# A change to a kernel

A Trainium2 kernel in Tile for eight cores. Each change is traced through the code before it is run; then its result is given, and at the end why.

## The inputs

From the reference program:

~~~python
D_MODEL = 2048
BATCH = 1
SEQ = 256
DEPTH = 1
CHUNK = 64
MEM_LEN = 256
FOX_HEADS = 8
FOX_HEAD_DIM = 128
FOX_WIDTH = FOX_HEADS * FOX_HEAD_DIM
LRU_WIDTH = 1024
LRU_BLOCKS = 8
LRU_BLOCK_DIM = LRU_WIDTH // LRU_BLOCKS
LRU_CONV = 4
LRU_C = 8.0
MEM_HEADS = 4
MEM_HEAD_DIM = 256
MEM_WIDTH = MEM_HEADS * MEM_HEAD_DIM
N_BRANCH = 3
BRANCH_WIDTH = 1024
FFN_HIDDEN = 5632
FFN_CONV = 3
Q_BLOCK = 128
EPS = 1e-6
IN_COLS = 3 * FOX_WIDTH + FOX_HEADS + 2 * LRU_WIDTH + MEM_WIDTH + N_BRANCH * D_MODEL
kernel_name = 'fox_rglru_mem_gated_hybrid'
~~~

The reference program's inputs, by name, type and shape, before any split over the cores:

~~~text
x: bfloat16 [1, 256, 2048]
mem: bfloat16 [1, 256, 2048]
g_mix: bfloat16 [1, 2048]
w_in: bfloat16 [1, 2048, 12296]
b_f: bfloat16 [1, 8]
g_q_fox: bfloat16 [1, 128]
g_k_fox: bfloat16 [1, 128]
w_lru_conv: bfloat16 [1, 4, 1024]
b_lru_conv: bfloat16 [1, 1024]
w_rg_a: bfloat16 [1, 8, 128, 128]
b_rg_a: bfloat16 [1, 8, 128]
w_rg_x: bfloat16 [1, 8, 128, 128]
b_rg_x: bfloat16 [1, 8, 128]
lru_lambda: bfloat16 [1, 1024]
g_mem: bfloat16 [1, 2048]
w_mem_kv: bfloat16 [1, 2048, 2048]
g_q_mem: bfloat16 [1, 256]
g_k_mem: bfloat16 [1, 256]
b_gate: bfloat16 [1, 3, 2048]
w_branch: bfloat16 [1, 3, 1024, 2048]
w_out: bfloat16 [1, 2048, 2048]
g_ffn: bfloat16 [1, 2048]
w_ffn_up: bfloat16 [1, 2048, 11264]
w_ffn_conv: bfloat16 [1, 3, 11264]
b_ffn_conv: bfloat16 [1, 11264]
w_ffn_down: bfloat16 [1, 5632, 2048]
~~~

## The kernel

This version passes the check below.

~~~python
import concourse.bass as bass
from concourse import mybir
from concourse.libnrt import logical_to_physical_core_id
BF = mybir.dt.bfloat16
F32 = mybir.dt.float32
ACT = mybir.ActivationFunctionType
OP = mybir.AluOpType
AX = mybir.AxisListType
EPS = 1e-6
ALL = ("core_a", "core_b", "hbm")
def input_shard_spec():
    return {
        "mem": (None, ALL, None),
        "w_lru_conv": (None, None, ALL),
        "b_lru_conv": (None, ALL),
        "w_rg_a": (None, ALL, None, None),
        "b_rg_a": (None, ALL, None),
        "w_rg_x": (None, ALL, None, None),
        "b_rg_x": (None, ALL, None),
        "lru_lambda": (None, ALL),
        "b_gate": (None, None, ALL),
        "w_branch": (None, None, None, ALL),
        "w_out": (None, None, ALL),
        "g_ffn": (None, ALL),
        "w_ffn_down": (None, None, ALL),
    }
def _phys(arm, r):
    base = arm.logical - arm.logical % 8
    return logical_to_physical_core_id(base + r, arm.node_id_4) % 8
def kernel(tc, ins, outs):
    nc = tc.nc
    out = outs[0]
    V, S, G = nc.vector, nc.scalar, nc.gpsimd
    NOSYNC = mybir.DependencyInfo(mybir.DependencyClass.NoSync, mybir.DependencyReason.DATA)
    class InOrder:
        prev = None
        def _put(self, i):
            if self.prev is not None:
                tc.add_manual_dep(i.ins, self.prev.ins.name, NOSYNC, reason="order")
            self.prev = i
            return i
        def matmul(self, *a, **k):
            return self._put(nc.tensor.matmul(*a, **k))
        def transpose(self, *a, **k):
            return self._put(nc.tensor.transpose(*a, **k))
    T = InOrder()
    pid = nc.sync.partition_id()
    w_in = ins["w_in"]
    from contextlib import ExitStack
    with ExitStack() as es:
        P = es.enter_context(tc.sbuf_pool(name="P", bufs=1))
        W = es.enter_context(tc.sbuf_pool(name="W", bufs=2))
        PS = es.enter_context(tc.psum_pool(name="PS", bufs=4))
        def mmt(name, w=512):
            return PS.tile([128, w], F32, name=name, tag="mm", bufs=4)
        def smt(name, w=512, dt=F32):
            return PS.tile([128, w], dt, name=name, tag="sm", bufs=2)
        def tpt(name, w=512):
            return PS.tile([128, w], BF, name=name, tag="tp", bufs=2)
        phases = {}
        SETS = ["natural_log_exp_and_others", "gelu_apprx_tanh_and_others"]
        def act(ph, *a, **k):
            if ph not in phases:
                ld = S.preload_act_table_set(SETS[(ph + 1) % 2])
                for i in phases.get(ph - 1, [None])[1:]:
                    tc.add_manual_dep(ld.ins, i.ins.name, NOSYNC, reason="table")
                phases[ph] = [ld]
            i = S.activation(*a, **k)
            tc.add_manual_dep(i.ins, phases[ph][0].ins.name, NOSYNC, reason="table")
            phases[ph].append(i)
            return i
        WF = P.tile([128, 8, 16], BF, name="WF")
        MEMT = P.tile([128, 8, 16, 32], BF, name="MEMT")
        QK = P.tile([128, 2, 256], F32, name="QK")
        VL = P.tile([128, 2, 256], F32, name="VL")
        LG = P.tile([128, 256], F32, name="LG")
        MQ = P.tile([128, 2, 128], F32, name="MQ")
        KV = P.tile([128, 2, 2, 256], F32, name="KV")
        EF = P.tile([128, 8, 256], BF, name="EF")
        EL = P.tile([128, 8, 256], BF, name="EL")
        EM = P.tile([128, 8, 2, 128], BF, name="EM")
        EMG = [P.tile([128, 8, 2, 128], BF, name=f"EMG{c}") for c in range(2)]
        EX = [P.tile([128, 8, 2, 128], BF, name=f"EX{c}") for c in range(2)]
        SSA = P.tile([8, 256], F32, name="SSA")
        shared = [WF, MEMT, QK, VL, LG, MQ, KV, EF, EL, EM, *EMG, *EX, SSA]
        mview = MEMT[:].rearrange("p r k t -> p (r k t)").rearrange("p (h r f) -> p h r f", h=2, r=8)
        EH = [mview[:, 0], mview[:, 1], EM[:].rearrange("p r d q -> p r (d q)"), *[e[:].rearrange("p r c q -> p r (c q)") for e in EMG]]
        EHM = EF[0:64]
        OUT = [e[:].rearrange("p r c q -> p r (c q)") for e in EX]
        ident = P.tile([128, 128], BF, name="ident")
        id32 = P.tile([128, 128], F32, name="id32")
        ones = P.tile([128, 128], BF, name="ones")
        ones32 = P.tile([128, 128], F32, name="ones32")
        tri = W.tile([128, 256], F32, name="tri", tag="t32", bufs=8)
        msk = P.tile([128, 128], F32, name="msk")
        b4 = P.tile([128, 128], F32, name="b4")
        cst = P.tile([128, 4], F32, name="cst")
        wz = W.tile([128, 512], BF, name="wz", tag="junk2", bufs=1)
        dummy = P.tile([128, 1], F32, name="dummy")
        s1 = P.tile([16, 128], BF, name="s1")
        s1m = P.tile([16, 128], BF, name="s1m")
        S.dma_start(out=s1[:], in_=ins["g_mix"][0].rearrange("(r p) -> r p", p=128))
        S.dma_start(out=s1m[:], in_=ins["g_mem"][0].rearrange("(r p) -> r p", p=128))
        V.memset(ident[:], 0.0)
        G.affine_select(out=ident[:], in_=ident[:], pattern=[[-1, 128]], compare_op=OP.not_equal, fill=1.0, base=0, channel_multiplier=1)
        V.memset(cst[:, 1:2], 1.0)
        eps_c, one_c, tiny_c = cst[:, 0:1], cst[:, 1:2], cst[:, 2:3]
        act(1, dummy[:], one_c, ACT.Ln)
        V.memset(ones[:], 1.0)
        V.memset(wz[:], 0.0)
        V.memset(cst[:, 0:1], EPS)
        V.memset(cst[:, 2:3], 1e-19)
        V.memset(cst[:, 3:4], 0.0)
        V.memset(ones32[:], 1.0)
        V.memset(b4[:], 1.0)
        V.memset(tri[:], 1.0)
        V.memset(msk[:], 0.0)
        V.tensor_copy(out=id32[:], in_=ident[:])
        memt = P.tile([128, 512], BF, name="memt")
        nc.gpsimd.dma_start(out=memt[:], in_=ins["mem"][0].rearrange("t (q d) -> (t q) d", q=4))
        G.affine_select(out=b4[:], in_=b4[:], pattern=[[-4, 32], [0, 4]], compare_op=OP.is_ge, fill=0.0, base=0, channel_multiplier=1)
        G.affine_select(out=b4[:], in_=b4[:], pattern=[[4, 32], [0, 4]], compare_op=OP.is_ge, fill=0.0, base=3, channel_multiplier=-1)
        G.affine_select(out=tri[:, 0:128], in_=tri[:, 0:128], pattern=[[1, 128]], compare_op=OP.is_ge, fill=0.0, base=0, channel_multiplier=-1)
        G.affine_select(out=msk[:], in_=msk[:], pattern=[[-1, 128]], compare_op=OP.is_ge, fill=-1e30, base=0, channel_multiplier=1)
        hist, bulk, small = [], [], []
        SYNC = mybir.DependencyInfo(mybir.DependencyClass.Sync, mybir.DependencyReason.DATA)
        gates = {}
        def wdma(dst, src, win=2, gate=None):
            bulk.append((dst, src, win, gate))
        def open_gate(name, op):
            tc.add_manual_dep(gates[name].ins, op.ins.name, SYNC, reason="let the exchange go first")
        def sdma(dst, src):
            small.append((dst, src))
        def flush(per):
            while bulk:
                dst, src, win, gate = bulk.pop(0)
                d = nc.sync.dma_start(out=dst, in_=src)
                if gate:
                    gates[gate] = d
                if len(hist) < 8:
                    win = 4
                if len(hist) >= win:
                    tc.add_manual_dep(d.ins, hist[-win].ins.name, SYNC, reason="pace")
                hist.append(d)
                for _ in range(per):
                    if small:
                        dst, src = small.pop(0)
                        nc.sync.dma_start(out=dst, in_=src)
        def wtile(name):
            return W.tile([128, 16, 256], BF, name=name, tag="w", bufs=6)
        def wload(name, src, pieces=2, gate=None, at=0):
            t = wtile(name)
            r = src.rearrange("(k p) f -> p k f", p=128)
            n = 16 // pieces
            for i in range(pieces):
                wdma(t[:, i * n:(i + 1) * n, :], r[:, i * n:(i + 1) * n, :], 4 if pieces == 4 else 2, gate if i == at else None)
            return t
        def col(w, off, n=256):
            return w[0, :, bass.ds(off, n)]
        xt = W.tile([128, 2, 2048], BF, name="xt", tag="w", bufs=6)
        xr_ = ins["x"][0].rearrange("(t p) f -> p t f", p=128)
        for i in range(4):
            nc.sync.dma_start(out=xt[:, :, i * 512:(i + 1) * 512], in_=xr_[:, :, i * 512:(i + 1) * 512])
        j256 = (pid // 2) * 256
        par = pid % 2
        wA = wload("wA", col(w_in, j256 + par * 1024), 4)
        wfl = P.tile([128, 16], BF, name="wfl")
        nc.gpsimd.dma_start(out=wfl[:].rearrange("p (k f) -> p k f", k=2),
                            in_=w_in[0, bass.ds(nc.gpsimd.partition_id() * 256, 256), 3072:3080].rearrange("(k p) f -> p k f", p=128))
        s2 = P.tile([128, 128], BF, name="s2")
        def row(r0, n, src):
            nc.gpsimd.dma_start(out=s2[r0:r0 + n, :], in_=src)
        row(16, 1, ins["g_q_fox"][:, :])
        row(17, 1, ins["g_k_fox"][:, :])
        row(15, 1, ins["lru_lambda"][:, :])
        row(8, 4, ins["w_lru_conv"][0])
        row(12, 1, ins["b_lru_conv"][:, :])
        row(13, 1, ins["b_rg_a"][0])
        row(14, 1, ins["b_rg_x"][0])
        row(0, 6, ins["b_gate"][0].rearrange("n (c p) -> (n c) p", p=128))
        row(6, 2, ins["g_ffn"][0].rearrange("(c p) -> c p", p=128))
        row(18, 2, ins["g_q_mem"][0].rearrange("(c p) -> c p", p=128))
        row(20, 2, ins["g_k_mem"][0].rearrange("(c p) -> c p", p=128))
        bft = P.tile([1, 8], BF, name="bft")
        nc.gpsimd.dma_start(out=bft[:], in_=ins["b_f"][:, :])
        wra = P.tile([128, 2, 128], BF, name="wra")
        nc.gpsimd.dma_start(out=wra[:, 0, :], in_=ins["w_rg_a"][0, 0])
        nc.gpsimd.dma_start(out=wra[:, 1, :], in_=ins["w_rg_x"][0, 0])
        s3 = P.tile([128, 128], BF, name="s3")
        cw, cb = ins["w_ffn_conv"], ins["b_ffn_conv"]
        for h in range(2):
            o = pid * 704 + h * 5632
            for v in range(4):
                src = (cw[0, v:v + 1, bass.ds(o, 704)] if v < 3 else cb[:, bass.ds(o, 704)])
                sdma(s3[h * 20 + v * 5:h * 20 + v * 5 + 5, :], src[0, 0:640].rearrange("(i p) -> i p", p=128))
                sdma(s3[40 + v:41 + v, h * 64:h * 64 + 64], src[:, 640:704])
        xown = P.tile([128, 2, 256], BF, name="xown")
        sdma(xown[:], ins["x"][0, :, bass.ds(pid * 256, 256)].rearrange("(t p) f -> p t f", p=128))
        wB = wload("wB", col(w_in, j256 + par * 1032 + 2048), 4)
        flush(0)
        wC = wload("wC", col(w_in, j256 + par * 1024 + 4104), 4)
        wKV = wload("wKV", col(ins["w_mem_kv"], j256 + par * 1024), 4, "kv", 2)
        flush(1)
        wG = [wload(f"wG{n}", col(w_in, pid * 256 + (6152 + n * 2048))) for n in range(3)]
        wbr0 = wtile("wbr0")
        wbr1 = P.tile([128, 8, 256], BF, name="wbr1")
        wbr = [wbr0[:, 0:8, :], wbr0[:, 8:16, :], wbr1[:]]
        rb = ins["w_branch"][0].rearrange("n (r p) f -> p (n r) f", p=128)
        for i in range(3):
            wdma(wbr[i], rb[:, i * 8:(i + 1) * 8, :])
        wo = wload("wo", ins["w_out"][0])
        wup = P.tile([128, 16, 2, 704], BF, name="wup")
        ru = ins["w_ffn_up"]
        for c0, c1 in ((0, 384), (384, 704)):
            for h in range(2):
                for k in range(4):
                    g = "up" if (c0, h, k) == (384, 0, 0) else None
                    wdma(wup[:, k * 4:(k + 1) * 4, h, c0:c1],
                         ru[0, k * 512:(k + 1) * 512, bass.ds(pid * 704 + h * 5632 + c0, c1 - c0)].rearrange("(k p) f -> p k f", p=128), 2 if c0 == 0 else 3, g)
        wd = []
        rd8 = ins["w_ffn_down"][0].rearrange("(r q) f -> r q f", r=8)
        for i in range(3):
            t = wtile(f"wd{i}")
            wd.append(t)
            for h in range(2):
                pc = 2 * i + h
                if pc < 5:
                    wdma(t[:, h * 8:(h + 1) * 8, :], rd8[:, pc * 128:(pc + 1) * 128, :].rearrange("r p f -> p r f"))
                else:
                    wdma(t[0:64, 8:16, :], rd8[:, 640:704, :].rearrange("r p f -> p r f"))
        flush(2)
        cc = es.enter_context(tc.collective(replica_groups=[list(range(8))], shared_outs=[t[:] for t in shared], sems=25))
        semi = iter(cc.sems)
        done = next(semi)
        sent = []
        def ag(dst, src, pat="R p f -> S p R f"):
            s = next(semi)
            inc = cc.remote_dma_broadcast_einops(dst[:], src, remote_sem=s, repeat=pat, local_sem=done)
            cc.wait_inc(s, inc, acquire=[dst[:]])
            sent.append((src, nc.gpsimd.remote_dma_broadcast_local_sem_inc))
        def p2p(plan, src_tile, acquire):
            s = next(semi)
            for arm in tc.SwitchCoreId([mybir.EngineType.Pool], n=128):
                rank, rid = arm.logical % 8, arm.pa.rid
                me, other = _phys(arm, rank), _phys(arm, rank ^ 1)
                tr, m = [], 0
                for (src, dst, to_me, ne) in plan(rank % 2):
                    mask = ((1 << ne) - 1) << m
                    m += ne
                    tr.append(bass.RemoteDMATransfer(dma_engine_mask=mask, srcs=[src], dsts=[
                        bass.Dst(dst, rid=rid, pnc=me if to_me else other, write_sem=s.sem)]))
                cc.remote_dma_fused(tr, local_sem=done)
            cc.wait_inc(s, 16, acquire=[t[:] for t in acquire], expected_ns=2000)
            sent.append((src_tile[:], 16))
        ag(WF, wfl[:])
        warm = smt("warm")
        for i in range(7):
            T.matmul(warm[:], lhsT=ones[:], rhs=wz[:], start=True, stop=True)
        g1p = tpt("g1p")
        T.transpose(g1p[:, 0:16], s1[:], ident[0:16, 0:16])
        g1 = P.tile([128, 16], F32, name="g1")
        V.tensor_copy(out=g1[:], in_=g1p[:, 0:16])
        hT = P.tile([128, 16, 256], BF, name="hT")
        ssx = P.tile([128, 2, 2], F32, name="ssx")
        for kt in range(16):
            tag = ("tp", "mm", "sm", "mm")[kt % 4]
            tp = PS.tile([128, 256], BF, name=f"xtp{kt}", tag=tag, bufs=4 if tag == "mm" else 2)
            for t in range(2):
                T.transpose(tp[:, t * 128:(t + 1) * 128], xt[:, t, kt * 128:(kt + 1) * 128], ident[:])
            if kt % 8 in (1, 4, 6):
                last_s = S.activation(hT[:, kt, :], tp[:], ACT.Copy, scale=g1[:, kt:kt + 1])
            else:
                last_v = V.tensor_scalar(hT[:, kt, :], tp[:], g1[:, kt:kt + 1], None, OP.mult)
        junk = W.tile([128, 1024], BF, name="junk", tag="t64", bufs=3)
        junkv = W.tile([128, 1024], BF, name="junkv", tag="t64", bufs=3)
        for i in range(2):
            q = S.activation(junk[:], xt[:, 0, i * 1024:(i + 1) * 1024], ACT.Square, accum_out=ssx[:, 0, i:i + 1])
            tc.add_manual_dep(q.ins, last_s.ins.name, NOSYNC, reason="order")
            last_s = q
            q = V.scalar_tensor_tensor(junkv[:], xt[:, 1, i * 1024:(i + 1) * 1024], 1.0, xt[:, 1, i * 1024:(i + 1) * 1024], OP.mult, OP.mult,
                                       accum_out=ssx[:, 1, i:i + 1])
            tc.add_manual_dep(q.ins, last_v.ins.name, NOSYNC, reason="order")
        ssx2 = P.tile([128, 2], F32, name="ssx2")
        V.tensor_reduce(ssx2[:], ssx[:], AX.X, OP.add)
        lnx = P.tile([128, 2], F32, name="lnx")
        rstdx = P.tile([128, 2], F32, name="rstdx")
        act(1, lnx[:], ssx2[:], ACT.Ln, bias=eps_c, scale=1.0 / 2048)
        rx = act(1, rstdx[:], lnx[:], ACT.Exp, scale=-0.5)
        dg = W.tile([128, 256], F32, name="dg", tag="t32", bufs=8)
        for t in range(2):
            V.tensor_scalar(dg[:, t * 128:(t + 1) * 128], id32[:], rstdx[:, t:t + 1], None, OP.mult)
        def block(name, w, rhs, hooks={}):
            ps = mmt(name)
            for u in range(32):
                if u in hooks:
                    hooks[u]()
                k, ct = u // 2, u % 2
                T.matmul(ps[:, ct * 256:(ct + 1) * 256], lhsT=w[:, k, ct * 128:(ct + 1) * 128], rhs=rhs(k),
                         start=(u == 0), stop=(u >= 30), skip_group_check=True)
            return ps
        def hk(k):
            return hT[:, k, :]
        def evac(name, ps, gate=None):
            o = W.tile([128, 2, 256], F32, name=name, tag="po", bufs=4)
            i = V.tensor_tensor(o[:], ps[:].rearrange("p (c t) -> p c t", c=2), rB2, OP.mult)
            if gate:
                open_gate(gate, i)
            return o
        def pair(o, dst):
            return lambda odd: [(o[:, odd, :], dst[:, odd, :], True, 8), (o[:, 1 - odd, :], dst[:, odd, :], False, 8)]
        pA = block("pA", wA, hk)
        rB = P.tile([128, 256], F32, name="rB")
        rB2 = rB[:].unsqueeze(1).to_broadcast([128, 2, 256])
        mloc = P.tile([128, 16, 32], BF, name="mloc")
        gm = P.tile([128, 16], F32, name="gm")
        gm4 = gm[:].rearrange("p (q j) -> p q j", q=4)
        ml4 = mloc[:].rearrange("p (q j) t -> p q j t", q=4)
        def norm_x():
            rbp = smt("rbp")
            T.matmul(rbp[:, 0:256], lhsT=ones32[:], rhs=dg[:], start=True, stop=True)
            V.tensor_copy(out=rB[:], in_=rbp[:, 0:256])
            oA = evac("oA", pA)
            p2p(pair(oA, QK), oA, [QK])
            msq = W.tile([128, 512], BF, name="msq", tag="junk2", bufs=1)
            mss = P.tile([128, 1], F32, name="mss")
            q = S.activation(msq[:], memt[:], ACT.Square, accum_out=mss[:])
            tc.add_manual_dep(q.ins, rx.ins.name, NOSYNC, reason="order")
            mbp = smt("mbp")
            T.matmul(mbp[:, 0:1], lhsT=b4[:], rhs=mss[:], start=True, stop=True)
            mln = P.tile([128, 1], F32, name="mln")
            act(1, mln[:], mbp[:, 0:1], ACT.Ln, bias=eps_c, scale=1.0 / 2048)
            act(1, mln[:], mln[:], ACT.Exp, scale=-0.5)
            V.tensor_scalar(memt[:], memt[:], mln[:], None, OP.mult)
        def mem_t():
            gmp = tpt("gmp")
            T.transpose(gmp[:, 0:16], s1m[:], ident[0:16, 0:16])
            V.tensor_copy(out=gm[:], in_=gmp[:, 0:16])
            tp = tpt("mtp")
            for jb in range(4):
                T.transpose(tp[:, jb * 128:(jb + 1) * 128], memt[:, jb * 128:(jb + 1) * 128], ident[:])
            for jb in range(4):
                V.tensor_tensor(ml4[:, :, jb, :], tp[:, jb * 128:(jb + 1) * 128].rearrange("p (t q) -> p q t", q=4),
                                gm4[:, :, jb:jb + 1].to_broadcast([128, 4, 32]), OP.mult)
            ag(MEMT, mloc[:], "R p k t -> S p R k t")
        pB = block("pB", wB, hk, {6: norm_x, 20: mem_t})
        oB = evac("oB", pB, "kv")
        p2p(pair(oB, VL), oB, [VL])
        bfp = smt("bfp")
        for t in range(2):
            for k in range(16):
                T.matmul(bfp[:, t * 8:t * 8 + 8], lhsT=hT[:, k, t * 128:(t + 1) * 128], rhs=WF[:, k // 2, (k % 2) * 8:(k % 2) * 8 + 8],
                         start=(k == 0), stop=(k == 15))
        T.matmul(bfp[:, 16:24], lhsT=ones[0:1, :], rhs=bft[:], start=True, stop=True)
        sq = W.tile([128, 2, 256], BF, name="sq", tag="junk2", bufs=1)
        sq_ = S.activation(sq[:], QK[:], ACT.Square)
        fz = P.tile([128, 6, 2, 8], F32, name="fz")
        bfb = P.tile([128, 8], F32, name="bfb")
        V.tensor_copy(out=bfb[:], in_=bfp[:, 16:24])
        V.tensor_tensor(fz[:, 0], bfp[:, 0:16].rearrange("p (t h) -> p t h", t=2), rstdx[:].unsqueeze(2).to_broadcast([128, 2, 8]), OP.mult)
        V.tensor_tensor(fz[:, 0], fz[:, 0], bfb[:].unsqueeze(1).to_broadcast([128, 2, 8]), OP.add)
        V.scalar_tensor_tensor(fz[:, 1], fz[:, 0], -1.0, fz[:, 0], OP.mult, OP.min)
        fe = act(1, fz[:, 2], fz[:, 1], ACT.Exp)
        tc.add_manual_dep(fe.ins, sq_.ins.name, NOSYNC, reason="order")
        act(1, fz[:, 3], fz[:, 2], ACT.Ln, bias=one_c)
        V.scalar_tensor_tensor(fz[:, 4], fz[:, 0], 0.0, fz[:, 3], OP.min, OP.subtract)
        lfB = W.tile([128, 2, 128], F32, name="lfB", tag="t32", bufs=8)
        V.tensor_copy(out=lfB[:], in_=fz[:, 4, :, bass.ds(V.partition_id(), 1)].to_broadcast([128, 2, 128]))
        cB0 = P.tile([128, 128], F32, name="cB0")
        cB1 = P.tile([128, 256], F32, name="cB1")
        def cumsum():
            cp = smt("cp")
            T.matmul(cp[:, 0:256], lhsT=lfB[:, 0, :], rhs=tri[:], start=True, stop=False)
            T.matmul(cp[:, 128:256], lhsT=lfB[:, 1, :], rhs=tri[:, 0:128], start=False, stop=True)
            V.tensor_tensor(cB0[:], cp[:, 0:128], msk[:], OP.subtract)
            V.tensor_copy(out=cB1[:, 0:128], in_=cp[:, 0:128])
            V.tensor_tensor(cB1[:, 128:256], cp[:, 128:256], msk[:], OP.subtract)
        g2p = tpt("g2p")
        T.transpose(g2p[:, 0:22], s2[0:22, :], ident[0:22, 0:22])
        g2 = P.tile([128, 22], F32, name="g2")
        V.tensor_copy(out=g2[:], in_=g2p[:, 0:22])
        hb = P.tile([128, 8], F32, name="hb")
        V.tensor_scalar(hb[:, 0:6], g2[:, 0:6], 0.5, None, OP.mult)
        V.tensor_scalar(hb[:, 6:8], g2[:, 13:15], 0.5, None, OP.mult)
        gqs = P.tile([128, 3], F32, name="gqs")
        V.tensor_scalar(gqs[:, 0:1], g2[:, 16:17], 128.0 ** -0.5, None, OP.mult)
        V.tensor_scalar(gqs[:, 1:3], g2[:, 18:20], 1.0 / 16, None, OP.mult)
        QKn = W.tile([128, 2, 256], F32, name="QKn", tag="t64", bufs=3)
        fox_rs = []
        def fox_n():
            np_ = smt("np")
            T.matmul(np_[:], lhsT=ones[:], rhs=sq[:].rearrange("p a b -> p (a b)"), start=True, stop=True)
            rs = W.tile([128, 2, 256], F32, name="rs", tag="t64", bufs=3)
            act(1, rs[:].rearrange("p a b -> p (a b)"), np_[:], ACT.Ln, bias=eps_c, scale=1.0 / 128)
            fox_rs.append(act(1, rs[:], rs[:], ACT.Exp, scale=-0.5))
            V.scalar_tensor_tensor(QKn[:, 0, :], QK[:, 0, :], gqs[:, 0:1], rs[:, 0, :], OP.mult, OP.mult)
            V.scalar_tensor_tensor(QKn[:, 1, :], QK[:, 1, :], g2[:, 17:18], rs[:, 1, :], OP.mult, OP.mult)
        def softmax(name, logits, n, ph):
            nm = P.tile([128, 3], F32, name=name + "m")
            pr = W.tile([128, 256], F32, name=name + "p", tag="t32", bufs=8)
            pn = W.tile([128, 256], BF, name=name + "n", tag="pn", bufs=2)
            V.tensor_reduce(nm[:, 0:1], logits, AX.X, OP.max, negate=True)
            act(ph, pr[:, 0:n], logits, ACT.Exp, bias=nm[:, 0:1], accum_out=nm[:, 1:2])
            V.reciprocal(nm[:, 2:3], nm[:, 1:2])
            V.tensor_scalar(pn[:, 0:n], pr[:, 0:n], nm[:, 2:3], None, OP.mult)
            return pn
        pns = []
        def fox_s():
            for qt in range(2):
                n = 128 * (qt + 1)
                lp = smt(f"lp{qt}")
                T.matmul(lp[:, 0:n], lhsT=QKn[:, 0, qt * 128:(qt + 1) * 128], rhs=QKn[:, 1, 0:n], start=True, stop=True)
                lg_ = W.tile([128, 256], F32, name=f"lgt{qt}", tag="t32", bufs=8)
                V.tensor_tensor(lg_[:, 0:n], lp[:, 0:n], (cB0 if qt == 0 else cB1)[:], OP.subtract)
                pns.append(softmax(f"sf{qt}", lg_[:, 0:n], n, 1))
        pC = block("pC", wC, hk, {8: fox_n, 18: cumsum})
        oC = evac("oC", pC)
        def planC(odd):
            if not odd:
                return [(oC[:, 0, :], LG[:], True, 8), (oC[:, 1, :], LG[:], False, 8)]
            r = []
            for d in range(2):
                r.append((oC[:, d, 128:256], MQ[:, d, :], True, 4))
                r.append((oC[:, d, 0:128], MQ[:, d, :], False, 4))
            return r
        p2p(planC, oC, [LG, MQ])
        vtok = P.tile([128, 2, 128], BF, name="vtok")
        xc = W.tile([128, 256], F32, name="xc", tag="t32", bufs=8)
        xcb = P.tile([128, 256], BF, name="xcb")
        def f32t(name):
            return W.tile([128, 256], F32, name=name, tag="t32", bufs=8)
        def fox_v():
            vTb = P.tile([128, 256], BF, name="vTb")
            V.tensor_copy(out=vTb[:], in_=VL[:, 0, :])
            vp = tpt("vp")
            for t in range(2):
                T.transpose(vp[:, t * 128:(t + 1) * 128], vTb[:, t * 128:(t + 1) * 128], ident[:])
            V.tensor_copy(out=vtok[:], in_=vp[:, 0:256].rearrange("p (t d) -> p t d", t=2))
        def lru_c():
            lx = VL[:, 1, :]
            cw_ = g2[:, 8:12]
            V.tensor_scalar(xc[:], lx, cw_[:, 3:4], g2[:, 12:13], OP.mult, OP.add)
            for i in range(1, 4):
                V.scalar_tensor_tensor(xc[:, i:256], lx[:, 0:256 - i], cw_[:, 3 - i:4 - i], xc[:, i:256], OP.mult, OP.add)
            V.tensor_copy(out=xcb[:], in_=xc[:])
        PT = P.tile([128, 384], BF, name="PT")
        def fox_p():
            fpt = tpt("fpt", 384)
            T.transpose(fpt[:, 0:128], pns[0][:, 0:128], ident[:])
            T.transpose(fpt[:, 128:256], pns[1][:, 0:128], ident[:])
            T.transpose(fpt[:, 256:384], pns[1][:, 128:256], ident[:])
            V.tensor_copy(out=PT[:], in_=fpt[:])
        def fox_y():
            yp = smt("yp")
            T.matmul(yp[:, 0:256], lhsT=vtok[:, 0, :], rhs=PT[:, 0:256], start=True, stop=False)
            T.matmul(yp[:, 128:256], lhsT=vtok[:, 1, :], rhs=PT[:, 256:384], start=False, stop=True)
            yf = P.tile([128, 256], BF, name="yf")
            V.tensor_copy(out=yf[:], in_=yp[:, 0:256])
            ag(EF, yf[:])
        lm = P.tile([128, 5], F32, name="lm")
        lam = g2[:, 15:16]
        V.tensor_scalar(lm[:, 0:1], lam, -1.0, None, OP.mult)
        V.tensor_tensor(lm[:, 1:2], lam, lm[:, 0:1], OP.min)
        le = act(1, lm[:, 2:3], lm[:, 1:2], ACT.Exp)
        tc.add_manual_dep(le.ins, fox_rs[0].ins.name, NOSYNC, reason="order")
        act(1, lm[:, 3:4], lm[:, 2:3], ACT.Ln, bias=one_c)
        V.scalar_tensor_tensor(lm[:, 4:5], lm[:, 0:1], 0.0, lm[:, 3:4], OP.max, OP.add)
        V.tensor_scalar(lm[:, 4:5], lm[:, 4:5], 4.0, None, OP.mult)
        lru = {}
        def lru_g():
            rp = smt("rp")
            for g in range(2):
                T.matmul(rp[:, g * 256:(g + 1) * 256], lhsT=wra[:, g, :], rhs=xcb[:], start=True, stop=True)
            tr, ti, ss, th, ux = [f32t(n) for n in ("tr", "ti", "ss", "th", "ux")]
            act(2, tr[:], rp[:, 0:256], ACT.Tanh, bias=hb[:, 6:7], scale=0.5)
            act(2, ti[:], rp[:, 256:512], ACT.Tanh, bias=hb[:, 7:8], scale=0.5)
            V.tensor_scalar(ss[:], tr[:], 1.0, lm[:, 4:5], OP.add, OP.mult)
            act(2, th[:], ss[:], ACT.Tanh)
            V.scalar_tensor_tensor(ux[:], ti[:], 1.0, xc[:], OP.add, OP.mult)
            lru.update(ss=ss, th=th, ux=ux)
        MQn = P.tile([128, 2, 128], F32, name="MQn")
        def mem_q():
            qsq = W.tile([128, 2, 128], BF, name="qsq", tag="junk2", bufs=1)
            S.activation(qsq[:], MQ[:], ACT.Square)
            qp = smt("qp")
            for d in range(2):
                T.matmul(qp[:, 0:128], lhsT=ones[:], rhs=qsq[:, d, :], start=(d == 0), stop=(d == 1))
            qrs = P.tile([128, 128], F32, name="qrs")
            act(1, qrs[:], qp[:, 0:128], ACT.Ln, bias=eps_c, scale=1.0 / 256)
            act(1, qrs[:], qrs[:], ACT.Exp, scale=-0.5)
            for d in range(2):
                V.scalar_tensor_tensor(MQn[:, d, :], MQ[:, d, :], gqs[:, 1 + d:2 + d], qrs[:], OP.mult, OP.mult)
        kvp = block("kvp", wKV, lambda k: MEMT[:, :, k, :], {0: fox_v, 4: fox_s, 6: lru_c, 26: fox_p})
        oKV = W.tile([128, 2, 256], F32, name="oKV", tag="po", bufs=4)
        V.tensor_copy(out=oKV[:], in_=kvp[:].rearrange("p (c t) -> p c t", c=2))
        p2p(lambda odd: [(oKV[:], KV[:, odd, :, :], True, 8), (oKV[:], KV[:, odd, :, :], False, 8)], oKV, [KV])
        def lru_h():
            gl = W.tile([128, 256], F32, name="gl", tag="t32", bufs=8)
            act(2, gl[:], LG[:], ACT.Gelu_apprx_tanh)
            ss, th, ux = lru["ss"], lru["th"], lru["ux"]
            dn, dl, aa = f32t("dn"), f32t("dl"), f32t("aa")
            ksq = W.tile([128, 2, 256], BF, name="ksq", tag="junk2", bufs=1)
            k_ = S.activation(ksq[:], KV[:, 0, :, :], ACT.Square)
            lru["ksq"] = ksq
            d_ = act(3, dn[:], th[:], ACT.Ln, bias=tiny_c, scale=2.0)
            tc.add_manual_dep(d_.ins, k_.ins.name, NOSYNC, reason="order")
            act(3, dl[:], th[:], ACT.Ln, bias=one_c)
            act(3, aa[:], ss[:], ACT.Exp, scale=-1.0)
            V.tensor_tensor(dn[:], dn[:], dl[:], OP.subtract)
            act(3, dn[:], dn[:], ACT.Exp, scale=0.5)
            V.scalar_tensor_tensor(ux[:], ux[:], 0.5, dn[:], OP.mult, OP.mult)
            hs = f32t("hs")
            V.tensor_tensor_scan(hs[:], aa[:], ux[:], 0.0, OP.mult, OP.add)
            yl = P.tile([128, 256], BF, name="yl")
            V.tensor_tensor(yl[:], hs[:], gl[:], OP.mult)
            ag(EL, yl[:])
        KT = W.tile([128, 2, 256], F32, name="KT", tag="t64", bufs=3)
        vmt = P.tile([128, 2, 256], BF, name="vmt")
        PTm = P.tile([128, 256], BF, name="PTm")
        pm = []
        def mem_k():
            ksq = lru["ksq"]
            kp = smt("kp")
            for d in range(2):
                T.matmul(kp[:, 0:256], lhsT=ones[:], rhs=ksq[:, d, :], start=(d == 0), stop=(d == 1))
            krs = W.tile([128, 256], F32, name="krs", tag="t64", bufs=3)
            act(3, krs[:], kp[:, 0:256], ACT.Ln, bias=eps_c, scale=1.0 / 256)
            act(3, krs[:], krs[:], ACT.Exp, scale=-0.5)
            for d in range(2):
                V.scalar_tensor_tensor(KT[:, d, :], KV[:, 0, d, :], g2[:, 20 + d:21 + d], krs[:], OP.mult, OP.mult)
        def mem_v():
            vtp = tpt("vtp")
            vmb = P.tile([128, 2, 256], BF, name="vmb")
            V.tensor_copy(out=vmb[:], in_=KV[:, 1, :, :])
            for mt in range(2):
                for d in range(2):
                    T.transpose(vtp[:, mt * 256 + d * 128:mt * 256 + (d + 1) * 128], vmb[:, d, mt * 128:(mt + 1) * 128], ident[:])
            V.tensor_copy(out=vmt[:], in_=vtp[:].rearrange("p (m d) -> p m d", m=2))
        def mem_s():
            mp = smt("mp")
            for d in range(2):
                T.matmul(mp[:, 0:256], lhsT=MQn[:, d, :], rhs=KT[:, d, :], start=(d == 0), stop=(d == 1))
            pm.append(softmax("sm", mp[:, 0:256], 256, 3))
        def mem_p():
            mpt = tpt("mpt")
            for mt in range(2):
                T.transpose(mpt[:, mt * 128:(mt + 1) * 128], pm[0][:, mt * 128:(mt + 1) * 128], ident[:])
            V.tensor_copy(out=PTm[:], in_=mpt[:, 0:256])
        def mem_y():
            ymp = smt("ymp")
            for d in range(2):
                for mt in range(2):
                    T.matmul(ymp[:, d * 128:(d + 1) * 128], lhsT=vmt[:, mt, d * 128:(d + 1) * 128], rhs=PTm[:, mt * 128:(mt + 1) * 128],
                             start=(mt == 0), stop=(mt == 1))
            ym = P.tile([128, 2, 128], BF, name="ym")
            V.tensor_copy(out=ym[:], in_=ymp[:, 0:256].rearrange("p (d q) -> p d q", d=2))
            ag(EM, ym[:], "R p d q -> S p R d q")
        tg = P.tile([128, 6, 256], BF, name="tg")
        hooks = [{0: mem_q, 5: fox_y, 10: lru_g, 12: lru_h}, {4: mem_k, 10: mem_v, 22: mem_s}, {6: mem_p, 14: mem_y}]
        zs = []
        for n in range(3):
            ps = block(f"pG{n}", wG[n], hk, hooks[n])
            z = W.tile([128, 2, 256], F32, name=f"zg{n}", tag="t64", bufs=3)
            V.tensor_tensor(z[:], ps[:].rearrange("p (c t) -> p c t", c=2), rB2, OP.mult)
            zs.append(z)
        for n in range(3):
            for ct in range(2):
                act(4, tg[:, n * 2 + ct, :], zs[n][:, ct, :], ACT.Tanh, bias=hb[:, n * 2 + ct:n * 2 + ct + 1], scale=0.5)
            V.tensor_scalar(tg[:, n * 2:n * 2 + 2, :], tg[:, n * 2:n * 2 + 2, :], 0.5, 0.5, OP.mult, OP.add)
        g3p = tpt("g3p")
        T.transpose(g3p[:, 0:44], s3[0:44, :], ident[0:44, 0:44])
        g3 = P.tile([128, 44], F32, name="g3")
        V.tensor_copy(out=g3[:], in_=g3p[:, 0:44])
        HALF = [slice(0, 128), slice(128, 256)]
        def brhs(n, k, hv):
            if n == 0:
                return EF[:, k, HALF[hv]]
            if n == 1:
                return EL[:, k, HALF[hv]]
            return EM[:, (k // 2) * 2 + hv, k % 2, :]
        def branch(hv):
            acc = None
            for n in range(3):
                ps = mmt(f"pb{hv}{n}")
                for ct in range(2):
                    for k in range(8):
                        T.matmul(ps[:, ct * 128:(ct + 1) * 128], lhsT=wbr[n][:, k, ct * 128:(ct + 1) * 128], rhs=brhs(n, k, hv),
                                 start=(k == 0), stop=(k == 7))
                g = W.tile([128, 2, 128], F32, name=f"gt{hv}{n}", tag="t32", bufs=8)
                V.tensor_tensor(g[:], tg[:, n * 2:n * 2 + 2, HALF[hv]], ps[:, 0:256].rearrange("p (c q) -> p c q", c=2), OP.mult)
                if n == 1:
                    V.tensor_tensor(g[:], g[:], acc[:], OP.add)
                if n == 2:
                    mg = W.tile([128, 2, 128], BF, name=f"mg{hv}", tag="b16", bufs=12)
                    V.tensor_tensor(mg[:], acc[:], g[:], OP.add)
                    ag(EMG[hv], mg[:], "R p c q -> S p R c q")
                acc = g
        for hv in range(2):
            branch(hv)
        px = [mmt(f"px{hv}") for hv in range(2)]
        x2T = P.tile([128, 2, 256], BF, name="x2T")
        s2q = W.tile([128, 2, 256], BF, name="s2q", tag="s2q", bufs=1)
        def px_v(hv):
            return px[hv][:, 0:256].rearrange("p (o q) -> p o q", o=2)
        for hv in range(2):
            for o in range(2):
                T.matmul(px[hv][:, o * 128:(o + 1) * 128], lhsT=xown[:, hv, o * 128:(o + 1) * 128], rhs=ident[:],
                         start=(o == 0), stop=False, skip_group_check=True)
        for hv in range(2):
            for o in range(2):
                for R in range(8):
                    for ct in range(2):
                        T.matmul(px[hv][:, o * 128:(o + 1) * 128], lhsT=wo[:, 2 * R + ct, o * 128:(o + 1) * 128], rhs=EMG[hv][:, R, ct, :],
                                 start=False, stop=(R == 7 and ct == 1), skip_group_check=True)
            xg = W.tile([128, 2, 128], BF, name=f"xg{hv}", tag="b16", bufs=12)
            x_ = V.tensor_tensor(xg[:], px_v(hv), g2[:, 6:8].unsqueeze(2).to_broadcast([128, 2, 128]), OP.mult)
            if hv == 1:
                open_gate("up", x_)
            ag(EX[hv], xg[:], "R p c q -> S p R c q")
            S.activation(s2q[:, :, HALF[hv]], px_v(hv), ACT.Square)
            V.tensor_copy(out=x2T[:, :, HALF[hv]], in_=px_v(hv))
        ssr = P.tile([1, 256], F32, name="ssr")
        r2 = P.tile([128, 256], F32, name="r2")
        def row_sums():
            sp = smt("sp")
            for o in range(2):
                T.matmul(sp[0:1, 0:256], lhsT=ones[:, 0:1], rhs=s2q[:, o, :], start=(o == 0), stop=(o == 1))
            V.tensor_copy(out=ssr[:], in_=sp[0:1, 0:256])
            ag(SSA, ssr[:], "R p f -> S (R p) f")
        def row_norm():
            sp2 = smt("sp2")
            T.matmul(sp2[:, 0:256], lhsT=ones32[0:8, :], rhs=SSA[:], start=True, stop=True)
            act(5, r2[:], sp2[:, 0:256], ACT.Ln, bias=eps_c, scale=1.0 / 2048)
            act(5, r2[:], r2[:], ACT.Exp, scale=-0.5)
        wmx = W.tile([128, 16, 2, 64], BF, name="wmx", tag="w", bufs=6)
        def up_w(kind, i, k):
            if kind == "m":
                return wmx[:, k, :, :].rearrange("p a b -> p (a b)")
            return wup[:, k, 0 if kind == "a" else 1, i * 128:(i + 1) * 128]
        order = [("a", 0), ("a", 1), ("a", 2), ("v", 0), ("v", 1), ("v", 2), ("a", 3), ("v", 3), ("a", 4), ("v", 4), ("m", 5)]
        pu = {}
        last_u = [None]
        def mm_up(t, ps, hv):
            for k in range(16):
                T.matmul(ps[:, HALF[hv]], lhsT=up_w(t[0], t[1], k), rhs=EX[hv][:, k // 2, k % 2, :], start=(k == 0), stop=(k == 15))
        def evac_up(t, ps):
            kd, i = t
            if kd == "m":
                c = [g3[:, 40 + v:41 + v] for v in range(4)]
            else:
                b = 0 if kd == "a" else 20
                c = [g3[:, b + v * 5 + i:b + v * 5 + i + 1] for v in range(4)]
            z = W.tile([128, 256], F32, name=f"z{kd}{i}", tag="t32", bufs=8)
            V.tensor_tensor(z[:], ps[:, 0:256], r2[:], OP.mult)
            u = W.tile([128, 256], F32, name=f"u{kd}{i}", tag="t32", bufs=8)
            S.activation(u[:], z[:], ACT.Identity, bias=c[3], scale=c[2])
            V.scalar_tensor_tensor(u[:, 1:256], z[:, 0:255], c[1], u[:, 1:256], OP.mult, OP.add)
            last_u[0] = V.scalar_tensor_tensor(u[:, 2:256], z[:, 0:254], c[0], u[:, 2:256], OP.mult, OP.add)
            return u
        for n, t in enumerate(order[:4]):
            pu[t] = mmt(f"pu{t[0]}{t[1]}")
            mm_up(t, pu[t], 0)
            if n == 1:
                row_sums()
        glu = {}
        for n, t in enumerate(order):
            if n >= 4:
                pu[t] = mmt(f"pu{t[0]}{t[1]}")
                mm_up(t, pu[t], 0)
            mm_up(t, pu[t], 1)
            if n == 0:
                row_norm()
            u = evac_up(t, pu[t])
            if n == 3:
                for q in range(4):
                    cpy = V.tensor_copy(out=wmx[:, q * 4:(q + 1) * 4], in_=wup[:, q * 4:(q + 1) * 4, :, 640:704])
                    tc.add_manual_dep(cpy.ins, last_u[0].ins.name, NOSYNC, reason="order")
            kd, i = t
            if kd == "m":
                ga = W.tile([128, 256], F32, name="gam", tag="t32", bufs=8)
                act(6, ga[0:64, :], u[0:64, :], ACT.Gelu_apprx_tanh)
                hm = W.tile([128, 256], BF, name="hm", tag="b16", bufs=12)
                V.tensor_tensor(hm[0:64, :], ga[0:64, :], u[64:128, :], OP.mult)
                ag(EHM, hm[0:64, :])
            elif kd == "a":
                ga = W.tile([128, 256], F32, name=f"ga{i}", tag="t32", bufs=8)
                act(6, ga[:], u[:], ACT.Gelu_apprx_tanh)
                glu[i] = ga
            else:
                h = W.tile([128, 256], BF, name=f"h{i}", tag="b16", bufs=12)
                V.tensor_tensor(h[:], glu[i][:], u[:], OP.mult)
                ag(EH[i], h[:])
        po = [mmt(f"po{t}") for t in range(2)]
        for t in range(2):
            for o in range(2):
                T.matmul(po[t][:, o * 128:(o + 1) * 128], lhsT=x2T[:, o, t * 128:(t + 1) * 128], rhs=ident[:],
                         start=(o == 0), stop=False, skip_group_check=True)
        def down(t, pc):
            w, b = (wd[2], 8) if pc == 5 else (wd[pc // 2], (pc % 2) * 8)
            for R in range(8):
                if pc == 5:
                    l, r = EHM[:, R, t * 128:(t + 1) * 128], w[0:64, b + R, :]
                else:
                    l, r = EH[pc][:, R, t * 128:(t + 1) * 128], w[:, b + R, :]
                T.matmul(po[t][:, 0:256], lhsT=l, rhs=r, start=False, stop=(pc == 5 and R == 7), skip_group_check=True)
        for t, pcs in ((1, (0,)), (0, (0, 1, 2, 3, 4, 5)), (1, (1, 2, 3, 4, 5))):
            for pc in pcs:
                down(t, pc)
            if pc == 5:
                ot = W.tile([128, 256], BF, name=f"ot{t}", tag="b16", bufs=12)
                V.tensor_copy(out=ot[:], in_=po[t][:, 0:256])
                ag(OUT[t], ot[:])
        cc.wait_inc(done, sum(n for _, n in sent), acquire_for_writing=[a for a, _ in sent], block_collective=True)
        for t in range(2):
            nc.sync.dma_start(out=out[0, t * 128:(t + 1) * 128, :].rearrange("p (r f) -> p r f", r=8), in_=OUT[t][:])
~~~

## The check

Each version is built for the chip and then run in the instruction-level simulator with its race detector on. The run must end, and the outputs must be finite and agree with the reference within bounds. A version can fail by a data race, a semaphore race, a deadlock, NaN or inf, wrong values, a read of memory that it has not written, or a refusal by the build. The simulator fills memory that was never written with NaN and refuses most reads of bytes that still belong to an earlier tile. Tile gives a tile its slot at its first write; tiles of one tag take their slots in the order in which the code first writes them, while other ready work may be reordered; a deadlock over slots is found when the kernel is built. The race detector takes semaphore waits and drains, with what follows from them, as order. Queue order serves between TensorE's matmuls and transposes, except in the row-tile case below; on another engine it does not order a compute instruction's write after an earlier compute instruction's read, whatever the distance. It also counts as data races, when nothing orders them, two engines on one PSUM bank and 32-partition quadrant, reads included; two matmuls from different row tiles of one tiling mode into one bank and quadrant; and two Pool instructions in which different Q7 cores both read or both write the same 16 partitions, the cores being counted from each operand's start partition. A wait on an engine's compute instruction covers its earlier compute instructions. Most reads of SBUF or PSUM bytes last written under another tensor's name are refused, padding included.

## Change 1, to the kernel above

~~~diff
--- before.py
+++ after.py
@@ -85,7 +85,7 @@
         shared = [WF, MEMT, QK, VL, LG, MQ, KV, EF, EL, EM, *EMG, *EX, SSA]
         mview = MEMT[:].rearrange("p r k t -> p (r k t)").rearrange("p (h r f) -> p h r f", h=2, r=8)
         EH = [mview[:, 0], mview[:, 1], EM[:].rearrange("p r d q -> p r (d q)"), *[e[:].rearrange("p r c q -> p r (c q)") for e in EMG]]
-        EHM = EF[0:64]
+        EHM = EF[:, 0:4, :]
         OUT = [e[:].rearrange("p r c q -> p r (c q)") for e in EX]
         ident = P.tile([128, 128], BF, name="ident")
         id32 = P.tile([128, 128], F32, name="id32")
@@ -214,7 +214,7 @@
         for c0, c1 in ((0, 384), (384, 704)):
             for h in range(2):
                 for k in range(4):
-                    g = "up" if (c0, h, k) == (384, 0, 0) else None
+                    g = {(0, 0, 3): "mg", (0, 1, 0): "xg0", (0, 1, 2): "xg1"}.get((c0, h, k))
                     wdma(wup[:, k * 4:(k + 1) * 4, h, c0:c1],
                          ru[0, k * 512:(k + 1) * 512, bass.ds(pid * 704 + h * 5632 + c0, c1 - c0)].rearrange("(k p) f -> p k f", p=128), 2 if c0 == 0 else 3, g)
         wd = []
@@ -227,15 +227,16 @@
                 if pc < 5:
                     wdma(t[:, h * 8:(h + 1) * 8, :], rd8[:, pc * 128:(pc + 1) * 128, :].rearrange("r p f -> p r f"))
                 else:
-                    wdma(t[0:64, 8:16, :], rd8[:, 640:704, :].rearrange("r p f -> p r f"))
+                    for r in range(8):
+                        wdma(t[r * 16:(r + 1) * 16, 8:12, :], rd8[r, 640:704, :].rearrange("(g p) f -> p g f", g=4), 4)
         flush(2)
-        cc = es.enter_context(tc.collective(replica_groups=[list(range(8))], shared_outs=[t[:] for t in shared], sems=25))
+        cc = es.enter_context(tc.collective(replica_groups=[list(range(8))], shared_outs=[t[:] for t in shared], sems=26))
         semi = iter(cc.sems)
         done = next(semi)
         sent = []
-        def ag(dst, src, pat="R p f -> S p R f"):
+        def ag(dst, src, pat="R p f -> S p R f", sizes=None):
             s = next(semi)
-            inc = cc.remote_dma_broadcast_einops(dst[:], src, remote_sem=s, repeat=pat, local_sem=done)
+            inc = cc.remote_dma_broadcast_einops(dst[:], src, remote_sem=s, repeat=pat, local_sem=done, sizes=sizes)
             cc.wait_inc(s, inc, acquire=[dst[:]])
             sent.append((src, nc.gpsimd.remote_dma_broadcast_local_sem_inc))
         def p2p(plan, src_tile, acquire):
@@ -591,7 +592,9 @@
                     V.tensor_tensor(g[:], g[:], acc[:], OP.add)
                 if n == 2:
                     mg = W.tile([128, 2, 128], BF, name=f"mg{hv}", tag="b16", bufs=12)
-                    V.tensor_tensor(mg[:], acc[:], g[:], OP.add)
+                    m_ = V.tensor_tensor(mg[:], acc[:], g[:], OP.add)
+                    if hv == 1:
+                        open_gate("mg", m_)
                     ag(EMG[hv], mg[:], "R p c q -> S p R c q")
                 acc = g
         for hv in range(2):
@@ -613,8 +616,7 @@
                                  start=False, stop=(R == 7 and ct == 1), skip_group_check=True)
             xg = W.tile([128, 2, 128], BF, name=f"xg{hv}", tag="b16", bufs=12)
             x_ = V.tensor_tensor(xg[:], px_v(hv), g2[:, 6:8].unsqueeze(2).to_broadcast([128, 2, 128]), OP.mult)
-            if hv == 1:
-                open_gate("up", x_)
+            open_gate(f"xg{hv}", x_)
             ag(EX[hv], xg[:], "R p c q -> S p R c q")
             S.activation(s2q[:, :, HALF[hv]], px_v(hv), ACT.Square)
             V.tensor_copy(out=x2T[:, :, HALF[hv]], in_=px_v(hv))
@@ -656,14 +658,14 @@
             V.scalar_tensor_tensor(u[:, 1:256], z[:, 0:255], c[1], u[:, 1:256], OP.mult, OP.add)
             last_u[0] = V.scalar_tensor_tensor(u[:, 2:256], z[:, 0:254], c[0], u[:, 2:256], OP.mult, OP.add)
             return u
-        for n, t in enumerate(order[:4]):
+        for n, t in enumerate(order[:3]):
             pu[t] = mmt(f"pu{t[0]}{t[1]}")
             mm_up(t, pu[t], 0)
             if n == 1:
                 row_sums()
         glu = {}
         for n, t in enumerate(order):
-            if n >= 4:
+            if n >= 3:
                 pu[t] = mmt(f"pu{t[0]}{t[1]}")
                 mm_up(t, pu[t], 0)
             mm_up(t, pu[t], 1)
@@ -680,7 +682,7 @@
                 act(6, ga[0:64, :], u[0:64, :], ACT.Gelu_apprx_tanh)
                 hm = W.tile([128, 256], BF, name="hm", tag="b16", bufs=12)
                 V.tensor_tensor(hm[0:64, :], ga[0:64, :], u[64:128, :], OP.mult)
-                ag(EHM, hm[0:64, :])
+                ag(EHM, hm[0:64, :], "R (g p) f -> S (R p) g f", {"g": 4})
             elif kd == "a":
                 ga = W.tile([128, 256], F32, name=f"ga{i}", tag="t32", bufs=8)
                 act(6, ga[:], u[:], ACT.Gelu_apprx_tanh)
@@ -694,21 +696,23 @@
             for o in range(2):
                 T.matmul(po[t][:, o * 128:(o + 1) * 128], lhsT=x2T[:, o, t * 128:(t + 1) * 128], rhs=ident[:],
                          start=(o == 0), stop=False, skip_group_check=True)
-        def down(t, pc):
+        def down(t, pc, c0, c1):
             w, b = (wd[2], 8) if pc == 5 else (wd[pc // 2], (pc % 2) * 8)
-            for R in range(8):
+            n = 4 if pc == 5 else 8
+            for R in range(n):
                 if pc == 5:
-                    l, r = EHM[:, R, t * 128:(t + 1) * 128], w[0:64, b + R, :]
+                    l, r = EHM[:, R, t * 128:(t + 1) * 128], w[:, b + R, c0:c1]
                 else:
-                    l, r = EH[pc][:, R, t * 128:(t + 1) * 128], w[:, b + R, :]
-                T.matmul(po[t][:, 0:256], lhsT=l, rhs=r, start=False, stop=(pc == 5 and R == 7), skip_group_check=True)
-        for t, pcs in ((1, (0,)), (0, (0, 1, 2, 3, 4, 5)), (1, (1, 2, 3, 4, 5))):
+                    l, r = EH[pc][:, R, t * 128:(t + 1) * 128], w[:, b + R, c0:c1]
+                T.matmul(po[t][:, c0:c1], lhsT=l, rhs=r, start=False, stop=(pc == 5 and R == 3), skip_group_check=True)
+        for t, pcs, c0, c1 in ((1, (0,), 0, 256), (0, (0, 1, 2, 3, 4, 5), 0, 256), (1, (1, 2, 3, 4, 5), 0, 128), (1, (1, 2, 3, 4, 5), 128, 256)):
             for pc in pcs:
-                down(t, pc)
+                down(t, pc, c0, c1)
             if pc == 5:
-                ot = W.tile([128, 256], BF, name=f"ot{t}", tag="b16", bufs=12)
-                V.tensor_copy(out=ot[:], in_=po[t][:, 0:256])
-                ag(OUT[t], ot[:])
+                last = (t, c0) == (1, 128)
+                ot = W.tile([128, c1 - c0], BF, name=f"ot{t}{c0}", tag="s2q" if last else "b16", bufs=1 if last else 12)
+                V.tensor_copy(out=ot[:], in_=po[t][:, c0:c1])
+                ag(OUT[t][:, :, c0:c1], ot[:])
         cc.wait_inc(done, sum(n for _, n in sent), acquire_for_writing=[a for a, _ in sent], block_collective=True)
         for t in range(2):
             nc.sync.dma_start(out=out[0, t * 128:(t + 1) * 128, :].rearrange("p (r f) -> p r f", r=8), in_=OUT[t][:])
~~~

### Trace

1. The diff, in order.
 - `EHM` changes from `EF[0:64]` to `EF[:, 0:4, :]`, that is [128, 4, 256].
 - The one gate "up" becomes "mg", "xg0" and "xg1" on wup pieces (0,0,3), (0,1,0) and (0,1,2).
 - The last w_ffn_down piece goes to `wd[2][:, 8:12]` in eight 16-partition DMAs.
 - `sems` goes from 25 to 26, and `ag` gets `sizes`.
 - The mg add of hv 1 opens "mg"; each xg opens its own gate.
 - The early hv-0 up loop covers three tiles (tag mm) instead of four.
 - hm is sent with "R (g p) f -> S (R p) g f", g=4.
 - `down` takes a column range, and pc 5 has 4 terms.
 - `po[1]` is evacuated in two halves, the last in tag s2q, with three OUT broadcasts.

2. Does the new tail contraction compute the same sum? hm has 64 rows, so g=4 gives p=16. Row g*16+p of rank R goes to partition R*16+p, slot g. The weights `rd8[r, 640:704, :]` by "(g p) f -> p g f" into `t[r*16:(r+1)*16, 8:12, :]` put row g*16+p of rank r at partition r*16+p, slot 8+g.
 - R=0, g=0, p=0: hidden row 640 of rank 0 on both sides.
 - R=3, g=2, p=5: partition 53, row 677 of rank 3 on both sides.
 - R=7, g=3, p=15: partition 127, row 703 on both sides.
 `EHM[:, R, ...]` against `w[:, 8+R, ...]` for R in 0..3 sums 4*128=512 products, equal to the former 8*64. The eight DMAs cover partitions 0 to 127 of slots 8 to 11; slots 12 to 15 are unwritten, and no matmul reads them.

3. Can the source pattern be addressed? The Trainium skill's page "DMA: Bandwidth & Descriptors" warns that a non-leading dimension stepping whole partitions in an SBUF-side access pattern mis-addresses. Here g steps 16 partitions on the source side if p leads. The call is an einops form whose splitting into transfers is not printed; `SSA` already places R in the partition dimension with "S (R p) f", so rank-dependent partition placement is served. The code behind the split of g and the `sizes` keyword is not printed; no printed line shows a mis-addressing.

4. May a remote hm land in EF while `branch` still reads it? In `branch`, EF is read by `brhs(0, k, hv)` only. A sender's hm needs `mm_up(("m",5), ..., 1)`, which reads EX[1], which needs this core's xg1, whose px matmuls come after this core's branch matmuls in the InOrder chain. The EX exchange closes it, for all 128 partitions as for 64.

5. Can the gates deadlock the sync queue? The wup piece (0,0,3) waits for mg1. mg1 needs wbr, tg, EF, EL, EM and the wG tiles; these loads are ahead of wup in `bulk`. xg0 and xg1 need wo (ahead), xown and g2. Small DMAs number 16+1=17: `flush(1)` issues 8 over the eight wC and wKV pieces, and `flush(2)` at two per piece issues the other 9 within five wG pieces. So xown and s3 precede every gate. Gate order mg1, xg0, xg1 matches the production order. wd0 to wd2 reuse slots of wKV, wG0 and wG1, and wmx that of wG2, all finished before mg. No cycle appears. Each `open_gate` name exists after `flush(2)`.

6. The pace chain: the eight tail DMAs pass win=4, and each waits on the fourth one back, which is earlier on the same queue. This closes.

7. PSUM tag mm, four slots. After px0 and px1 come a0, a1, a2 and then v0, now in the main loop. At n=0, a0 gets its second half, `row_norm` runs and a0 is evacuated; at n=3, v0 is allocated with a0 already evacuated. The first-write order is unchanged. `row_sums` still runs at n=1, and the wmx copy still follows v0's evac at n=3.

8. Do the half evacuations of `po[1]` collide? `V.tensor_copy` reads `po[1][:, 0:128]`, and the next matmuls write `po[1][:, 128:256]`: same bank, same quadrants. PSUM collision applies to disjoint columns as well. However, both accesses are on one tile, and Tile's bank-level dependency tracking orders two engines on one bank within a tensor, so the second half's first matmul waits for the copy. The suspicion closes at the price of a stall.

9. Accumulation flags in `po[1]`. The x2T matmul with o=0 has start=True and clears the bank; o=1 finds bits clear and overwrites. pc 0 adds over 0:256, then pcs 1 to 5 over 0:128, then 1 to 5 over 128:256. Each column gets pc 0 through 5 once. A stop at pc 5, R=3 for the first half has no effect on bits, per the Trainium skill's PSUM page, and the matmuls carry `skip_group_check=True`. For t=0 one range 0:256 runs all six.

10. Slots for the outputs. Tag b16 now holds mg 2, xg 2, h 5, hm 1, ot00, ot10: 12 of 12. `ot1128` is [128,128] BF, 256 bytes, in the 1024-byte s2q slot; s2q's readers are `row_sums` matmuls, long past. It is fully written before its broadcast reads it, under its own name.

11. OUT halves: `OUT[1][:, :, 0:128]` and `[:, :, 128:256]` are disjoint columns of EX[1], shape [128, 8, 128], matching "S p R f" with f=128. A sender reaches OUT only after EHM from all ranks, hence after every core's last EX read. The final output DMA follows both acquired waits. Semaphores: done, 4 p2p, and broadcasts WF, MEMT, EF, EL, EM, 2 EMG, 2 EX, SSA, 5 EH, EHM, 3 OUT =19, for a total of 24, within 26. `sent` sums the added increment automatically.

12. Weighing. The riskiest printed access is the copy of half of `po[1]` beside matmuls into the same bank, closed by Tile's same-tensor bank tracking. The einops split of hm over partitions is the remaining uncertainty and rests on unprinted code. No printed line shows a fault, so the forecast is a pass.

Verdict before the run: it passes the check (chance of passing: 77 in 100).

### Result

The version passed the check.

## Why change 1 passed

A near version deadlocked:

~~~text
concourse.bass_interp.DeadlockException: Deadlock detected!
Tile ot1128_2234 (needed by I-2235, InstTensorCopy from kernel.py::711) is waiting for a slot of tag 'b16' of pool 'W' (bufs=12); all of that tag's slots are held by h0_1781, h1_1824, h2_1867, h3_1951, h4_2035, hm_2080, mg0_1450, mg1_1512, ot00_2146, ot10_2190, xg0_1556, xg1_1594.
If the tiles on a line above must be live at the same time, raise bufs= for their tag or give some of them another tag.
Core 0, ins I-2236, InstRemoteDMABroadcastHostgenTriggerAnt from kernel.py::238 deadlocked waiting for instruction I-2235, InstTensorCopy from kernel.py::711 to complete in instruction I-2236
[cut]
~~~

From that version to this one (the hunks that bear on the fault; 4 others are left out):

~~~diff
--- before.py
+++ after.py
@@ -698,15 +699,17 @@
         def down(t, pc, c0, c1):
             w, b = (wd[2], 8) if pc == 5 else (wd[pc // 2], (pc % 2) * 8)
-            for R in range(8):
+            n = 4 if pc == 5 else 8
+            for R in range(n):
                 if pc == 5:
-                    l, r = EHM[:, R, t * 128:(t + 1) * 128], w[0:64, b + R, c0:c1]
+                    l, r = EHM[:, R, t * 128:(t + 1) * 128], w[:, b + R, c0:c1]
                 else:
                     l, r = EH[pc][:, R, t * 128:(t + 1) * 128], w[:, b + R, c0:c1]
-                T.matmul(po[t][:, c0:c1], lhsT=l, rhs=r, start=False, stop=(pc == 5 and R == 7), skip_group_check=True)
+                T.matmul(po[t][:, c0:c1], lhsT=l, rhs=r, start=False, stop=(pc == 5 and R == 3), skip_group_check=True)
         for t, pcs, c0, c1 in ((1, (0,), 0, 256), (0, (0, 1, 2, 3, 4, 5), 0, 256), (1, (1, 2, 3, 4, 5), 0, 128), (1, (1, 2, 3, 4, 5), 128, 256)):
             for pc in pcs:
                 down(t, pc, c0, c1)
             if pc == 5:
-                ot = W.tile([128, c1 - c0], BF, name=f"ot{t}{c0}", tag="b16", bufs=12)
+                last = (t, c0) == (1, 128)
+                ot = W.tile([128, c1 - c0], BF, name=f"ot{t}{c0}", tag="s2q" if last else "b16", bufs=1 if last else 12)
                 V.tensor_copy(out=ot[:], in_=po[t][:, c0:c1])
                 ag(OUT[t][:, :, c0:c1], ot[:])
~~~

The tightest place is tag `b16` of pool `W`, which has `bufs=12`. Before the last output tile it holds mg0, mg1, xg0, xg1, h0 to h4, hm, ot00 and ot10, exactly twelve. Each is the source of a broadcast. `ag` records it in `sent`, and its release is declared only by the final `cc.wait_inc(done, ..., acquire_for_writing=..., block_collective=True)`, which totals all sends. That call stands after the last `ag`, so none of the twelve slots comes back before the last tile is sent.

Splitting the t=1 output adds a thirteenth such tile, ot1128. The near version gave it `tag="b16", bufs=12`; the build found it waiting for a slot, listed these twelve holders, and showed the broadcast waiting for its copy.

Here `tag="s2q" if last else "b16", bufs=1 if last else 12` sends it elsewhere. The one s2q slot was held by `s2q`, which is no broadcast source: its only readers are the matmuls in `row_sums`, which do not depend on the last output. Its 1024 bytes per partition hold the 256 of ot1128.

The other lines that differ in the printed hunk change the tail contraction, which the message does not touch; the four hunks left out cannot be judged here.

On a chip. No chip run of this version is shown, and a pass in the simulator leaves that open.

The trace in hindsight. The forecast was right. Step 10 decided it: it counted 12 of 12 and put `ot1128` in the s2q slot, though it did not say why the twelve stay held, namely the single wait on `done` after all sends. Step 12 ranked the PSUM copy as riskiest; the near run shows the slot count was.

One step is false in a detail. Step 5 says that "xown and s3 precede every gate", but the gate "kv" sits on the third wKV piece in `flush(1)`, before which the code has issued only six of the 17 small DMAs. This does no harm: the evacuation of `oB` that opens "kv" needs neither xown nor s3, and the three new gates do come after all 17.



Step 3 rested on left-out einops code; the pass settles that doubt for the simulator only.

To carry over. When a change adds a broadcast source tile whose release is one wait placed after all sends, count every live tile of its tag against `bufs`, and check that the slot it takes instead had only readers that finish earlier.
